# A change to a kernel

A Trainium2 kernel in raw Bass. Each change is traced through the code before it is run; then its result is given, and at the end why.

## The inputs

From the reference program:

~~~python
D_MODEL = 1024
BATCH = 1
SEQ = 256
DEPTH = 2
N_A_LAYERS = DEPTH // 2
N_B_LAYERS = DEPTH - N_A_LAYERS
LRU_WIDTH = D_MODEL * 3 // 2
LRU_BLOCKS = 16
LRU_BLOCK_W = LRU_WIDTH // LRU_BLOCKS
CONV_WIDTH = 4
LRU_C = 8.0
N_Q_HEADS = 16
N_KV_HEADS = 2
GROUP = N_Q_HEADS // N_KV_HEADS
HEAD_DIM = 64
ATT_WIDTH = N_Q_HEADS * HEAD_DIM
WINDOW = 128
BLOCK = 128
EPS = 1e-6
DEPTH_2 = 1
N_HEADS_MOBA = 8
N_HEADS_SB = 8
D_MOBA = N_HEADS_MOBA * HEAD_DIM
D_SB = N_HEADS_SB * HEAD_DIM
MOBA_BLOCK = 256
MOBA_TOP_K = 3
Q_CHUNK = 128
ROPE_THETA = 500000.0
ROPE_DIM = HEAD_DIM // 4
D_FF = 2816
FFN_RES = 0.5
D_IN = 3 * D_MOBA + 3 * D_SB + 2 * D_MODEL
NEG = -1e30
_drawn_inputs = setup_inputs
def setup_inputs(seed=0):
    out = dict(first_inputs(seed))
    for name, value in second_inputs(seed + 1).items():
        if name != "x":
            out[name + "_2"] = value
    return out
def setup_inputs(seed=0):
    import zlib
    import numpy as np
    out = dict(_drawn_inputs(seed))
    spreads = {}
    factors = {'a_norm_g': 5.197,
     'a_gate_r_b': 8.0,
     'a_gate_i_b': 8.0,
     'kv_norm_g': 8.0,
     'k_norm_g': 8.0,
     'b_norm_g': 8.0,
     'q_norm_g': 8.0,
     'sinks': 41.343,
     'ffn1_norm_2': 21.744,
     'mix_norm_2': 21.824,
     'b_gate_2': 200.0,
     'ffn2_norm_2': 23.864}
    for name, (base, spread) in spreads.items():
        noise = np.random.default_rng([zlib.crc32(name.encode()), seed]).standard_normal(out[name].shape)
        drawn = base * np.exp(spread * noise) if base else spread * noise
        out[name] = __import__('jax').numpy.asarray(drawn.astype(out[name].dtype))
    for name, factor in factors.items():
        out[name] = (out[name] * factor).astype(out[name].dtype)
    return out
~~~

## The kernel

This version passes the check below. Parts that the changes do not touch are left out, as marked.

~~~python
from contextlib import ExitStack
import numpy as np
import concourse.bass as bass
from concourse import mybir
F32 = mybir.dt.float32
F32R = mybir.dt.float32r
I32 = mybir.dt.int32
ACT = mybir.ActivationFunctionType
ALU = mybir.AluOpType
AX = mybir.AxisListType
P = 128
T = 256
# ... lines 13 to 18 left out
LG = 4
# ... lines 20 to 30 left out
SC = T + P
# ... lines 32 to 46 left out
STACK = [(1, 0, 32, 0, 2, 0), (1, 96, 32, 0, 0, 96), (1, 32, 32, 1, 2, 0), (1, 64, 32, 1, 0, 96),
         (0, 0, 64, 0, 1, 0), (0, 64, 64, 1, 1, 0), (2, 64, 64, 0, 1, 64), (2, 0, 64, 1, 1, 64)]
C_X, C_G, C_AO, C_KV, C_Q, C_BG, C_BO, C_F1, C_D1 = 0, 6, 12, 18, 19, 23, 27, 31, 53
C_MIX, C_BR, C_WO, C_F2, C_D2, C_END = 64, 84, 88, 92, 114, 125
H_RI = [8, 12, 18, 22]
def half_of(chunk):
    return 2 * chunk + 2 * sum(h <= 2 * chunk + 2 * g for g, h in enumerate(H_RI))
# ... lines 54 to 62 left out
LAG = 4
# ... lines 64 to 88 left out
def gate_bank(c):
    return (4, 5, 0, 4, 5, 7)[c]
def mix_bank(c):
    return 7 if c == 6 else 4 + c % 2
def constants():
    c = np.zeros((P, N_CONST), np.float32)
    p = np.arange(P)[:, None]
    j = np.arange(P)[None, :]
    c[:, IDENT:IDENT + P] = p == j
    c[:, TRI:TRI + P] = p >= j
    k = np.arange(T)[None, :]
    dist = P + p - k
    c[:, DIST:DIST + T] = np.where((dist >= 0) & (dist < P), dist, np.float32(1e33))
    c[:, CMASK:CMASK + T] = np.where(dist >= 0, 0.0, -BIG)
    past = np.where(p < j, 0.0, -BIG)
    c[:, SBMASK:SBMASK + P] = past
    c[:, SBMASK + T:SBMASK + SC] = past
    c[:, FREQ:FREQ + ROT] = np.float32(500000.0) ** (-np.arange(ROT, dtype=np.float32) * np.float32(2.0) / np.float32(2 * ROT))
    return c
def build(nc, I, out):
    ctx = ExitStack()
    with ctx:
        def sb(name, shape, dt=F32):
            return ctx.enter_context(nc.sbuf_tensor(name, shape, dt))
        def sem(name):
            return ctx.enter_context(nc.semaphore(name))
        stage = sb("stage", [P, 2, 2, HALF])
        w_hi = sb("w_hi", [P, RING, HALF], F32R)
        w_lo = sb("w_lo", [P, RING, HALF], F32R)
        gate_st = sb("gate_st", [P, 2, 2, GATE_COLS])
        xres = sb("xres", [P, KD, T])
        acts = sb("acts", [P, 30, 2, T], F32R)
        a_hi, a_lo = acts[:, :, 0, :], acts[:, :, 1, :]
        arena = sb("arena", [P, 62, T])
        rows_n = sb("rows_n", [KD, P])
        rows_a = sb("rows_a", [ROWS_A, P])
        rows_b = sb("rows_b", [ROWS_B, P])
        par_n = sb("par_n", [P, KD])
        par_a = sb("par_a", [P, ROWS_A])
        par_b = sb("par_b", [P, ROWS_B])
        con = sb("con", [P, N_CONST])
        ones = sb("ones", [P, P])
        eps = sb("eps", [P, 1])
        pos = sb("pos", [P, TB], I32)
        angle = sb("angle", [P, 3, TB * ROT])
        sink = sb("sink", [P, NQ])
        cosine = sb("cosine", [P, TB, 2 * ROT])
        sine = sb("sine", [P, TB, 2 * ROT])
        half_pi = sb("half_pi", [P, 1])
        q_gain = sb("q_gain", [P, 1])
        lam = sb("lam", [P, 8, LT])
        n_ms = sb("n_ms", [P, TB])
        n_std = sb("n_std", [P, TB])
        n_rstd = sb("n_rstd", [P, TB])
        spread = sb("spread", [P, T])
        fin_gain = sb("fin_gain", [P, D])
        fin_ms, fin_ba = sb("fin_ms", [P, 4]), sb("fin_ba", [P, TB])
        head_sq = sb("head_sq", [P, 5 * 8])
        head_std = sb("head_std", [P, 5 * 8])
        head_inv = sb("head_inv", [P, 5 * 8])
        top = sb("top", [P, 2 * (NQ + NH)])
        ntop = sb("ntop", [P, 2 * (NQ + NH)])
        rsum = sb("rsum", [P, 2 * (NQ + NH)])
        rden = sb("rden", [P, 2 * (NQ + NH)])
        two = [ctx.enter_context(nc.psum_tensor(f"bank{2 * b}", [P, 2, 512], F32)) for b in range(4)]
        bank = [two[b // 2][:, b % 2, :] for b in range(8)]
        def tiles(t, n=1):
            return arena[:, t:t + n, :].rearrange("p t n -> p (t n)")
        flat = arena[:, :, :].rearrange("p t n -> p (t n)")
        SQ, XNF = 24, 32
        x_tok = tiles(48, 8).rearrange("p (b d) -> p b d", b=TB)
        x_rst = tiles(XNF, 8).rearrange("p (b d) -> p b d", b=TB)
        XB, GATE, RR, II, AA = 0, 12, 24, 36, 48
        gate_hi = tiles(GATE, 12).rearrange("p (g w n) -> p g w n", g=2, w=2)
        def stacked(g, m):
            n = 3 * g + m
            return acts[:, 20 + n // 2, n % 2, :]
        x_in, con_in = [sem(f"x_in{tb}") for tb in range(TB)], sem("con_in")
        xs_a, xs_d, xt_done, w_first, w_first_hi, ms_part = (
            sem(n) for n in ("xs_a", "xs_d", "xt_done", "w_first", "w_first_hi", "ms_part"))
# ... lines 169 to 175 stand in the diff
        std_ready, rstd_ready, rb_ready, rb_sb = sem("std_ready"), sem("rstd_ready"), sem("rb_ready"), sem("rb_sb")
        xn_ready, xh_ready, xl_ready = sem("xn_ready"), sem("xh_ready"), sem("xl_ready")
        xh_second = sem("xh_second")
        par_t, par_ready, lam_e, lam_step, lam_ready = (
            sem(n) for n in ("par_t", "par_ready", "lam_e", "lam_step", "lam_ready"))
        conv_b, conv_s, conv_x, xbh, xbl = sem("conv_b"), sem("conv_s"), sem("conv_x"), sem("xbh"), sem("xbl")
        ri_sig = sem("ri_sig")
        lru_a, lru_t, lru_aa, lru_m, lru_s, lru_bx, lru_b, lru_h, lru_silu = (
            sem(n) for n in ("lru_a", "lru_t", "lru_aa", "lru_m", "lru_s", "lru_bx", "lru_b", "lru_h", "lru_silu"))
        gate_raw, y_f, y_hi, y_lo = sem("gate_raw"), sem("y_f"), sem("y_hi"), sem("y_lo")
        qg_ready, sink_col = sem("qg_ready"), sem("sink_col")
        hn_inv = sem("hn_inv")
        v_raw, tok_raw = sem("v_raw"), sem("tok_raw")
        sq_add, sq_sum, sq_half = sem("sq_add"), sem("sq_sum"), sem("sq_half")
        q_raw, hn_sq, hn_sum, hn_std, hn_tok, hn_turn, hn_done = (
            sem(n) for n in ("q_raw", "hn_sq", "hn_sum", "hn_std", "hn_tok", "hn_turn", "hn_done"))
        bias_ready, s_done, s_max, s_neg, p_exp, den_inv, p_norm, p_last, t_done, t_out, o_done, o_out = (
            sem(n) for n in ("bias_ready", "s_done", "s_max", "s_neg", "p_exp", "den_inv", "p_norm", "p_last",
                             "t_done", "t_out", "o_done", "o_out"))
        ff_g, ff_u, m_val = sem("ff_g"), sem("ff_u"), sem("m_val")
        ff_low, ff_add, down_low = sem("ff_low"), sem("ff_add"), sem("down_low")
        silu_b, gate_up, yb_f, yb_hi, yb_lo = (sem(n) for n in ("silu_b", "gate_up", "yb_f", "yb_hi", "yb_lo"))
        ff_silu, ff_f, ff_hi, ff_lo = sem("ff_silu"), sem("ff_f"), sem("ff_hi"), sem("ff_lo")
        trig_s, trig_r, trig_abs, trig_ready = sem("trig_s"), sem("trig_r"), sem("trig_abs"), sem("trig_ready")
        m_raw, rope_a, rope_done = sem("m_raw"), sem("rope_a"), sem("rope_done")
        rope_turn, rope_out = sem("rope_turn"), sem("rope_out")
        z_done, z_sb, sb_abs, sb_exp, sb_ln, sp_done, c_done, d_done, w_exp = (
            sem(n) for n in ("z_done", "z_sb", "sb_abs", "sb_exp", "sb_ln", "sp_done", "c_done", "d_done", "w_exp"))
        sp_hi, sp_lo, tri_in = sem("sp_hi"), sem("sp_lo"), sem("tri_in")
        ym_hi, ym_lo, g_sig = sem("ym_hi"), sem("ym_lo"), sem("g_sig")
        br_done, mg_a, mg_b, mg_f, mg_hi, mg_lo = (
            sem(n) for n in ("br_done", "mg_a", "mg_b", "mg_f", "mg_hi", "mg_lo"))
        fin_acc, fin_sq, fin_g, fin_bias, fin_std, fin_inv = (
            sem(n) for n in ("fin_acc", "fin_sq", "fin_g", "fin_bias", "fin_std", "fin_inv"))
        fin_gain_in, fin_a, fin_d, out_done = sem("fin_gain_in"), sem("fin_a"), sem("fin_d"), sem("out_done")
        def source(n):
            for g, h in enumerate(H_RI):
                if n in (h, h + 1):
                    return (gate_st, gate_hi)[g // 2][:, g % 2, n - h, :], gate_in[g // 2], 16 * 2 * len(GATE_PIECES + GATE_AGAIN)
            chunk = next(c for c in range(C_END) if half_of(c) == n - n % 2)
            return stage[:, chunk % 2, n % 2, :], stage_in[2 * (chunk % 2) + n % 2], 16 * (chunk // 2 + 1)
        def each(t2):
            return t2.rearrange("p (t n) -> p t n", n=T)
        def wide(t3):
            return t3.rearrange("p t n -> p (t n)")
        def score_buf(n):
            at = 24 * T + n % (LAG + 1) * (SC + 2)
            return flat[:, at:at + SC + 2]
        def score_parts(n, sinks):
            s = score_buf(n)
            return [s[:, 0:P + sinks], s[:, P + 1:SC + 1 + sinks]]
        def prob_t(n):
            after = 24 * T + (LAG + 1) * (SC + 2)
            six = (after, after + SC, 59 * T, 59 * T + SC, 38 * T, 45 * T)
            at = six[n % 6]
            return flat[:, at:at + SC]
        def dist_bias(n):
            return tiles(53 + n % 6)
        def stick_z(n):
            return flat[:, 48 * T + n * SC:48 * T + (n + 1) * SC]
        def stick_sp(n):
            return flat[:, 24 * T + (n % 2) * SC:24 * T + (n % 2 + 1) * SC]
        def stick_two(n):
            two_parts = acts[:, 16 + 2 * (n % 2):18 + 2 * (n % 2), :, :].rearrange("p k s t -> p (k s t)")
            return two_parts[:, 0:SC], two_parts[:, SC:2 * SC]
        tri, all_ones = acts[:, 24, 0, 0:P], acts[:, 24, 0, P:T]
        def stick_ln(n):
            return flat[:, 27 * T + (n % 3) * SC:27 * T + (n % 3 + 1) * SC]
        def mix_tok(n):
            return tiles(48 + 2 * (n % 2), 2)
        def by_tok(n):
            return tiles(47) if n == 0 else tiles(36 + 2 * (n % 2), 2)
        def tok_sq(n):
            return tiles(49 + 2 * (n % 2), 1 if n == 0 else 2)
        def head_cols(n):
            return slice(8 * n, 8 * n + (4 if n == 0 else 8))
        k_twice = tiles(45, 2)
        ident = con[:, IDENT:IDENT + P]
        GAINS = [par_n[:, :]] + [par_b[:, g:g + KD] for g in (KV_G, B_G, F1_G, MIX_G, F2_G, FIN_G)]
        block = ctx.enter_context(nc.Block())
        @block.sync
        def _(sp):
            xt = I["x"].rearrange("o (b p) d -> p (o b) d", p=P)
            for tb in range(TB):
                sp.dma_start(x_tok[:, tb, :], xt[:, tb, :]).then_inc(x_in[tb], 16)
            def load(chunk, src, first=None):
                n = src.shape[1] // 2
                for h in range(2):
                    if first is not None:
                        sp.wait_ge(w_done, first + h)
                    sp.dma_start(stage[:, chunk % 2, h, :].rearrange("p (b n) -> p b n", b=n),
                                 src[:, h * n:(h + 1) * n, :]).then_inc(stage_in[2 * (chunk % 2) + h], 16)
            def col(w, j):
                return w.rearrange("(k p) n -> p k n", p=P)[:, :, bass.ds(j * T, T)]
            def row(w, j):
                return w[bass.ds(j * T, T), :].rearrange("(k p) n -> p k n", p=P)
            def split(chunk):
# ... lines 273 to 281 stand in the diff
                    with sp.Fori(0, turns) as i:
                        for b in range(2):
                            load(chunk + j + b, view(i * 2 + (j + b)), base + 2 * b + i * 4)
                    j += 2 * turns
                for r in range(j, n):
                    load(chunk + r, view(r), split(chunk + r - 2))
            def pairs(chunk, wa, wb):
                base = split(chunk - 2)
                with sp.Fori(0, DFF // T) as i:
                    load(chunk, col(wa, i), base + i * 4)
                    load(chunk + 1, col(wb, i), base + 2 + i * 4)
            def col_pairs(chunk, n, w):
                base = split(chunk - 2)
                with sp.Fori(0, n) as i:
# ... lines 296 to 301 stand in the diff
                                   (LAM, "a_lambda", LT)):
                sp.dma_start(rows_a[first:first + n, :], I[name].rearrange("o (k p) -> (o k) p", p=P))\
                    .then_inc(rows_a_in, 16)
            sp.dma_start(rows_a[CONV_W:CONV_W + CONV * LT, :],
                         I["a_conv_w"].rearrange("o c (k p) -> (o c k) p", p=P)).then_inc(rows_a_in, 16)
# ... lines 307 to 313 stand in the diff
            stream(C_BO, 4, lambda j: row(I["b_w_out"][0], j))
            pairs(C_F1, I["ffn1_w_gate_2"][0], I["ffn1_w_up_2"][0])
            stream(C_D1, 11, lambda j: row(I["ffn1_w_down_2"][0], j))
            col_pairs(C_MIX, 3, I["w_in_2"][0])
            stream(C_MIX + 6, 14, lambda j: col(I["w_in_2"][0], j + 6))
            stream(C_BR, 2, lambda j: row(I["w_branch_moba_2"][0], j))
            stream(C_BR + 2, 2, lambda j: row(I["w_branch_sb_2"][0], j))
            stream(C_WO, 4, lambda j: row(I["w_out_2"][0], j))
            pairs(C_F2, I["ffn2_w_gate_2"][0], I["ffn2_w_up_2"][0])
            stream(C_D2, 11, lambda j: row(I["ffn2_w_down_2"][0], j))
            o = out.rearrange("o (b p) (h n) -> (o b) h p n", p=P, h=2)
            for q in range(4):
                sp.wait_ge((fin_a, fin_d)[q % 2], q // 2 + 1)
                sp.dma_start(o[q // 2, q % 2], tiles(8 + 2 * q, 2)).then_inc(out_done, 16)
            sp.wait_ge(out_done, 64)
        @block.gpsimd
        def _(pool):
            pool.memset(ones[:, :], 1.0).then_inc(set_done, 1)
            pool.memset(eps[:, :], EPS).then_inc(set_done, 1)
# ... lines 333 to 345 stand in the diff
                    blocks = I[name][0].rearrange("(g b) i j -> b i g j", b=4)
# ... lines 347 to 360 stand in the diff
                    .then_inc(rows_b_in, 16)
            for first, name in ((KV_G, "kv_norm_g"), (FIN_G, "final_norm_2")):
                pool.dma_start(rows_b[first:first + KD, :], I[name].rearrange("(k p) -> k p", p=P))\
                    .then_inc(rows_b_in, 16)
            for h in range(2):
                pool.dma_start(rows_b[K_G:K_G + 1, h * HD:(h + 1) * HD], I["k_norm_g"].rearrange("(o d) -> o d", o=1))\
                    .then_inc(rows_b_in, 16)
                pool.dma_start(rows_b[Q_G:Q_G + 1, h * HD:(h + 1) * HD], I["q_norm_g"]).then_inc(rows_b_in, 16)
            pool.dma_start(con[:, P:N_CONST], I["constants"][:, P:N_CONST]).then_inc(con_in, 16)
# ... lines 370 to 378 stand in the diff
                pool.tensor_tensor(tiles(XB + 3 * g, 3), tiles(AA + 3 * g, 3), tiles(AA + 3 * g, 3), ALU.mult)\
                    .then_inc(lru_aa, 1)
            def square_sums(n):
                def plus(a, b, w):
                    pool.tensor_tensor(tiles(SQ + a, w), tiles(SQ + a, w), tiles(SQ + b, w), ALU.add).then_inc(sq_add, 1)
                pool.wait_ge(xl_ready, KD * (n + 2))
                pool.wait_ge(sq_ready, 4 * n)
                done = 3 * POOL_SUMS.index(n)
                plus(0, 2, 2)
                plus(4, 6, 2)
                pool.wait_ge(sq_add, done + 2)
                plus(0, 4, 2)
                pool.wait_ge(sq_add, done + 3)
                pool.tensor_tensor(tiles(SQ), tiles(SQ), tiles(SQ + 1), ALU.add).then_inc(sq_sum, 1)
            def normalise(n):
                pool.wait_ge(den_inv, n + 1)
                for q, s in enumerate(score_parts(n, 0)):
                    pool.tensor_scalar(s, s, rden[:, 2 * n + q:2 * n + q + 1], 1.0, ALU.mult, ALU.mult).then_inc(p_norm, 1)
            def sinks_beside(n):
                s = score_buf(n)
                pool.tensor_copy(s[:, P:P + 1], sink[:, n:n + 1])
                pool.tensor_copy(s[:, SC + 1:SC + 2], sink[:, n:n + 1]).then_inc(sink_col, 1)
            pool.wait_ge(con_in, 16)
            pool.wait_ge(hn_done, 1)
            pool.wait_ge(sink_in, 16)
            for r in range(-3, NQ + 2):
                if 0 <= r + 2 < NQ:
                    sinks_beside(r + 2)
                if r + 3 < NQ:
                    if r >= 3:
                        pool.wait_ge(s_max, 2 * (r - 2))
                    pool.tensor_scalar(dist_bias(r + 3), con[:, DIST:DIST + T], -SLOPES[r + 3], 1.0, ALU.mult, ALU.mult)\
                        .then_inc(bias_ready, 1)
                if 2 <= r < NQ:
                    normalise(r - 2)
            pool.dma_start(fin_gain[:, :], I["final_norm_2"].rearrange("(o d) -> o d", o=1).to_broadcast([P, D]))\
                .then_inc(fin_gain_in, 16)
            for h in range(NH):
                normalise(NQ + h)
                if h == 0:
                    pool.wait_ge(xl_ready, KD * 5)
                    pool.tensor_copy(tri, con[:, TRI:TRI + P]).then_inc(tri_in, 1)
                    pool.tensor_copy(all_ones, ones[:, :]).then_inc(tri_in, 1)
        @block.tensor
        def _(pe):
            SPLIT = ((w_hi, a_hi), (w_hi, a_lo), (w_lo, a_hi))
            def passes(dst, slot, c, k, start, stop):
                for n, (w, a) in enumerate(SPLIT):
                    mm = pe.matmul(dst, w[:, slot, c:c + P],
                                   a[:, k, :] if isinstance(k, int) else a[:, bass.ds(k, 1), :],
                                   start=start and n == 0, stop=stop and n == 2, skip_group_check=True)
                return mm
            def by_token(dst, slot, c, n, k, tb, start, stop):
                for i, (w, a) in enumerate(SPLIT):
                    mm = pe.matmul(dst, a[:, k, tb * P:(tb + 1) * P], w[:, slot, c:c + n],
                                   start=start and i == 0, stop=stop and i == 2, skip_group_check=True)
                return mm
            def turn_ahead(k):
                if k >= 2:
                    pe.wait_ge(xs_a, k // 2)
                pe.wait_ge(xs_d, k // 2 + 2)
                if k >= 3:
                    pe.wait_ge(xl_ready, k - 2)
                if k == 2:
                    pe.wait_ge(par_ready, 1)
                for tb in range(TB):
                    mm = pe.transpose(bank[5 + k % 3][:, tb * P:(tb + 1) * P], x_rst[:, tb, k * P:(k + 1) * P], ident)
                mm.then_inc(xt_done, 1)
            def col_half(chunk, h, b, first_tile=0, normed=None, ready=None, token=False):
                half = half_of(chunk) + h
                if chunk == C_X and h == 0:
                    pe.wait_ge(w_first, 1)
                else:
                    pe.wait_ge(w_done, half + 1 if ready is None else ready)
                for kk in range(4):
                    k = 4 * h + kk
                    if chunk == C_X:
                        if k == 2:
                            pe.wait_ge(w_done, 1)
                        if k < KD - 2:
# ... lines 459 to 470 left out
            def wide_half(chunk, h, p, normed=None, ready=None):
                half = half_of(chunk) + h
                pe.wait_ge(w_done, half + 1 if ready is None else ready)
                for kk in range(4):
# ... lines 475 to 477 left out
                    for m in range(2):
                        c = kk * T + m * P
                        pe.matmul(two[p][:, m, :], w_hi[:, half % RING, c:c + P], wide(acts[:, k, :, :]),
# ... lines 481 to 484 left out
            def token_piece(chunk, j, banks, normed=None):
                half = half_of(chunk) + j
# ... lines 487 to 494 left out
            def col_chunk(chunk, b, **kw):
                for h in range(2):
                    col_half(chunk, h, b, **kw)
            def row_half(chunk, h, k, acc=(0, 1, 2, 3), first=False, last=None, ready=None, later=None):
                half = half_of(chunk) + h
# ... lines 500 to 517 left out
                pe.wait_ge(x_ready, 20)
                for tb, h in TOKEN_BANKS:
                    for q in range(4):
                        pe.matmul(token_bank(tb, h)[:, q * P:(q + 1) * P], xres[:, 4 * h + q, tb * P:(tb + 1) * P], ident,
                                  is_transpose=True, start=q == 0, stop=False, skip_group_check=True)
                for c in range(10):
                    pe.wait_ge(ff_lo, first + c + 1)
                    for r in range(2):
                        half = half_of(c_down + c) + r
                        pe.wait_ge(w_done, half + 1)
                        for tb, h in TOKEN_BANKS:
                            mm = row_by_token(half, 8 + 2 * c + r, tb, h)
                        mm.then_inc(ring_free, 1)
                pe.wait_ge(ff_lo, first + 11)
                half = half_of(c_down + 10)
                pe.wait_ge(w_done, half + 2)
                for tb, h in TOKEN_BANKS:
                    row_by_token(half, 28, tb, h)
                    row_by_token(half + 1, 29, tb, h).then_inc(fin_acc, 1)
            def row_tail(chunk, k, acc=(0, 1, 2, 3), last=None):
                half = half_of(chunk)
                pe.wait_ge(w_done, half + 2)
                for b in range(4):
                    for h in range(2):
                        for m in (2 * b, 2 * b + 1):
                            mm = passes(bank[acc[b]][:, (m % 2) * T:(m % 2 + 1) * T], (half + h) % RING, m * P, k + h,
                                        False, h == 1)
                        if b == 3:
                            mm.then_inc(ring_free, 1)
                    if b < 3:
                        mm.then_inc(last, 1)
            def down_unit(half, k, m, start=False, stop=False):
                w, b = slice(m * P, (m + 1) * P), bank[down_bank(m)]
                both = wide(acts[:, k, :, :]) if isinstance(k, int) else acts[:, bass.ds(k, 1), :, :]
                high = a_hi[:, k, :] if isinstance(k, int) else a_hi[:, bass.ds(k, 1), :]
                pe.matmul(b[:, :], w_hi[:, half % RING, w], both, start=start, stop=False, skip_group_check=True)
                return pe.matmul(b[:, 0:T], w_lo[:, half % RING, w], high, start=False, stop=stop, skip_group_check=True)
            def mean_squares(n, b):
                pe.wait_ge(sq_sum, n)
                for tb in range(TB):
                    mm = pe.matmul(bank[b][:, tb:tb + 1], tiles(SQ)[:, tb * P:(tb + 1) * P], ones[:, 0:1],
                                   start=True, stop=True)
                mm.then_inc(ms_ready, 1)
            def roots(n, b):
                pe.wait_ge(rstd_ready, n + 1)
                for tb in range(TB):
                    mm = pe.matmul(bank[b][:, tb * P:(tb + 1) * P], n_rstd[:, tb:tb + 1].to_broadcast([P, P]),
                                   ident, start=True, stop=True)
                mm.then_inc(rb_ready, 1)
            def warm(n):
                for _ in range(n):
                    pe.matmul(bank[4][:, 0:P], ones[:, :], ones[:, :], start=True, stop=True)
            pe.wait_ge(set_done, 1)
            warm(WARM[0])
            pe.wait_ge(id_in, 16)
            pe.wait_ge(rows_n_in, 16)
            pe.transpose(bank[7][:, 0:KD], rows_n[:, :], con[0:KD, IDENT:IDENT + KD]).then_inc(par_t, 1)
            for tb in range(TB):
                pe.wait_ge(x_in[tb], 16)
                for m in range(KD):
                    c = (m % 2) * T + tb * P
                    mm = pe.transpose(bank[m // 2][:, c:c + P], x_tok[:, tb, m * P:(m + 1) * P], ident)
                    if tb == 1 and m % 2:
                        mm.then_inc(acc_done, 1)
            warm(WARM[1])
            turn_ahead(0)
            turn_ahead(1)
            def gates(g):
                banks = ((0, 1, 2), (3, 6, 7))[g % 2]
                pe.wait_ge(xbl, (3 * g + 2) // 2 + 1)
                if g == 1:
                    pe.wait_ge(par_ready, 2)
                if g >= 2:
                    pe.wait_ge(ri_sig, 2 * (g - 1))
                def place(w, m):
                    q = 3 * w + m
                    return bank[banks[q // 2]][:, (q % 2) * T:(q % 2 + 1) * T], q % 2 == 0
                for w in range(2):
                    half = H_RI[g] + w
                    pe.wait_ge(w_done, half + 1)
# ... lines 598 to 604 stand in the diff
                        dst, _ = place(w, m)
                        pe.matmul(dst, w_hi[:, half % RING, c:c + P], stacked(g, m), start=False, stop=False,
                                  skip_group_check=True)
                        mm = pe.matmul(dst, w_lo[:, half % RING, c:c + P], stacked(g, m), start=False, stop=True,
                                       skip_group_check=True)
                    mm.then_inc(ring_free, 1)
            for c in range(6):
                if c == 1:
                    pe.wait_ge(par_ready, 1)
                if c >= 2:
                    pe.wait_ge(conv_x, 2 * (c - 1))
                col_chunk(C_X + c, 4 + c % 2, normed=0)
                if c == 0:
                    pe.wait_ge(rows_a_in, 16 * 5)
                    pe.transpose(bank[7][:, 0:ROWS_A], rows_a[:, :], con[0:ROWS_A, IDENT:IDENT + ROWS_A])\
                        .then_inc(par_t, 1)
                if c == 3:
                    pe.wait_ge(x_ready, 4)
                if c in (3, 4):
                    gates(c - 3)
            pe.wait_ge(conv_x, 10)
            for c in range(6):
                if c == 1:
                    pe.wait_ge(conv_x, LT)
                if c == 3:
                    pe.wait_ge(ri_sig, 2 * LG)
                if c in (3, 4):
                    pe.wait_ge(gate_raw, c - 2)
                col_chunk(C_G + c, gate_bank(c))
                if c < 2:
                    gates(2 + c)
                if c == 3:
                    pe.wait_ge(rows_b_in, 16 * 11)
                    pe.transpose(bank[6][:, 0:ROWS_B], rows_b[:, :], con[0:ROWS_B, IDENT:IDENT + ROWS_B])\
                        .then_inc(par_t, 1)
            pe.wait_ge(gate_raw, 3)
            for c in range(5):
                for h in range(2):
                    pe.wait_ge(y_lo, (2 * c + h) // 3 + 1)
                    row_half(C_AO + c, h, 8 + 2 * c + h, first=c == 0 and h == 0)
            pe.wait_ge(y_lo, LG)
            row_tail(C_AO + 5, 18, last=acc_done)
            def head_turn(n):
                pe.wait_ge(hn_tok, n + 1)
                if n >= 2:
                    pe.wait_ge(hn_done, n - 1)
                src = k_twice if n == 0 else by_tok(n)
                for m in range(2):
                    for tb in range(TB):
                        mm = pe.transpose(bank[turn_bank(n)][:, m * T + tb * P:m * T + (tb + 1) * P],
                                          src[:, tb * T + m * P:tb * T + (m + 1) * P], ident)
                mm.then_inc(hn_turn, 1)
            def swa_half(j):
                s, h = divmod(j, 2)
                if h == 0 and s >= 3:
                    last = {3: 1, 4: 0}.get(s, s - 1)
                    if last < 5:
                        pe.wait_ge(tok_raw, last + 1)
                    else:
                        pe.wait_ge(q_raw, last - 4)
                    if last == 0:
                        pe.wait_ge(v_raw, 2)
                if s == 0:
                    col_half(C_KV, h, 4, first_tile=8, normed=1, token=True)
                else:
                    col_half(C_KV + s, h, swa_bank(s), normed=2 if s == 1 else None, token=s < 5)
            pe.wait_ge(con_in, 16)
            for j in range(10):
                swa_half(j)
                if j == 3:
                    mean_squares(1, 2)
                if j == 4:
                    roots(1, 3)
                for n in HEAD_TURN.get(j, ()):
                    head_turn(n)
            def scores_of_two(n, q, k, t):
                if n < NQ:
                    pe.wait_ge(hn_done, 2 + n // 4)
                if n == NQ:
                    pe.wait_ge(s_max, 2 * NQ)
# ... lines 685 to 699 left out
            def turn(n):
# ... lines 701 to 709 left out
                for c in range(3):
                    at = c * P + (c > 0)
                    mm = pe.transpose(bank[2 + n % 2][:, c * P:(c + 1) * P], p[:, at:at + P], ident)
# ... lines 713 to 769 left out
            def ffn(n, c_pair, c_down, normed):
                first = n * (FT // 2)
                def pair(j, i=0, normed=None):
# ... lines 773 to 786 left out
                pair(0, normed=normed)
                pair(1)
                pair(2)
                with pe.Fori(0, (FT // 2 - 3) // 2) as i:
                    pair(3, i)
                    pair(4, i)
# ... lines 793 to 803 left out
                for part in ((4, 5, 6, 7), (0, 1, 2, 3)):
                    if part[0] == 0:
                        pe.wait_ge(ff_add, FT)
                    for h in range(2):
                        for m in part:
                            mm = down_unit(base + h, 8 + h, m, start=h == 0)
                        if part[0] == 0:
# ... lines 811 to 956 left out
        def _(act):
# ... lines 958 to 1048 left out
            gate_end = {H_RI[g] + 1: g for g in range(LG)}
# ... lines 1050 to 1061 left out
            for n in range(half_of(C_G + 2)):
# ... lines 1063 to 1111 left out
            def silu(c):
# ... lines 1113 to 1115 left out
                else:
                    act.wait_ge(ring_free, half_of(C_G + c) + 2)
# ... lines 1118 to 1186 left out
            def softmax_exp(n, sinks):
# ... lines 1188 to 1190 left out
                for q, s in enumerate(score_parts(n, sinks)):
                    at = slice(2 * n + q, 2 * n + q + 1)
                    e = f(s, s, ACT.Exp, bias=ntop[:, at], accum_out=rsum[:, at])
# ... lines 1194 to 1241 left out
            def ffn(n, c_pair, c_down):
                first, base = n * (FT // 2), half_of(c_pair) + 4
                def pair(j, i=0):
# ... lines 1245 to 1270 left out
                for j in range(3):
                    pair(j)
                with act.Fori(0, (FT // 2 - 3) // 2) as i:
                    pair(3, i)
                    pair(4, i)
# ... lines 1276 to 1293 left out
            def mix_values(c):
# ... lines 1295 to 1300 left out
                for tb in range(TB):
                    at = 20 * T + tb * 512 + (c % 2) * T
                    v = f(flat[:, at:at + T], bank[4 + c % 2][:, tb * T:(tb + 1) * T], ACT.Identity,
# ... lines 1304 to 1363 left out
            for i, (t, n) in enumerate(MERGED):
# ... lines 1365 to 1398 left out
        def _(dve):
# ... lines 1400 to 1513 left out
            def xb_lo(c):
                dve.wait_ge(xbh, c + 1)
                low(8 + 2 * c, tiles(XB + 2 * c, 2), 2).then_inc(xbl, 1)
# ... lines 1517 to 1556 left out
            def gate_out(c):
                dve.wait_ge(ring_free, half_of(C_G + c) + 2)
                dve.tensor_copy(tiles(GATE + 2 * c, 2), bank[gate_bank(c)][:, :]).then_inc(gate_raw, 1)
            for n in range(half_of(C_G + 2)):
                if n - 1 in x_end:
                    xb_lo(x_end[n - 1])
                if n in (half_of(C_G) + 2, half_of(C_G + 1) + 2):
                    gate_out((n - half_of(C_G)) // 4)
# ... lines 1565 to 1701 left out
            def masked_max(n, bias, floor):
# ... lines 1703 to 1706 left out
                for q, (c, w) in enumerate(((0, P), (P, T))):
# ... lines 1708 to 1733 left out
            def normalise_last(n):
                dve.wait_ge(den_inv, n + 1)
                for q, s in enumerate(score_parts(n, 0)):
# ... lines 1737 to 1790 left out
            def angles():
# ... lines 1792 to 1804 left out
                for part in TURN_PARTS:
                    step(dve.scalar_tensor_tensor(r, turns, -part, r, ALU.mult, ALU.add))
                dve.tensor_scalar(r, r, -PI_LOW, PI_LOW, ALU.max, ALU.min).then_inc(trig_r, 1)
            def ffn(n, c_pair, c_down):
                first, base = n * (FT // 2), half_of(c_pair) + 4
                def pair(j, i=0):
# ... lines 1811 to 1850 left out
                    else:
                        at = bass.ds(i * 4 + (8 + 2 * j), 2)
                        dve.tensor_tensor(a_lo[:, at, :], each(hid), a_hi[:, at, :].bitcast(F32), ALU.subtract)\
                            .then_inc(ff_lo, 1)
                for j in range(3):
                    pair(j)
                with dve.Fori(0, (FT // 2 - 3) // 2) as i:
                    pair(3, i)
                    pair(4, i)
# ... lines 1860 to 2063 left out
~~~

## The check

Each version is built for the chip and then run in the instruction-level simulator with its race detector on. The run must end, and the outputs must be finite and agree with the reference within bounds. A version can fail by a data race, a semaphore race, a deadlock, NaN or inf, wrong values, a read of memory that it has not written, or a refusal by the build. The simulator fills memory that was never written with NaN and refuses most reads of bytes that still belong to an earlier tile.

## Change 1, to the kernel above

~~~diff
--- before.py
+++ after.py
@@ -169,7 +169,7 @@
         rows_n_in, rows_a_in, rows_b_in = sem("rows_n_in"), sem("rows_a_in"), sem("rows_b_in")
         pos_in, sink_in, id_in = sem("pos_in"), sem("sink_in"), sem("id_in")
         stage_in = [sem(f"stage_in{q}") for q in range(4)]
-        gate_in, stack_done = [sem("gate_in0"), sem("gate_in1")], sem("stack_done")
+        gate_in, stack_in = [sem("gate_in0"), sem("gate_in1")], [sem(f"stack_in{g}") for g in range(LG)]
         set_done = sem("set_done")
         hi_done, w_done, ring_free = sem("hi_done"), sem("w_done"), sem("ring_free")
         acc_done, x_ready, sq_ready, ms_ready = sem("acc_done"), sem("x_ready"), sem("sq_ready"), sem("ms_ready")
@@ -273,9 +273,6 @@
                 return half_of(chunk) + 1
             def stream(chunk, n, view):
                 j = 0
-                while j < n and chunk + j < C_G + 3:
-                    load(chunk + j, view(j), split(chunk + j - 2) if chunk + j >= 2 else None)
-                    j += 1
                 turns = (n - j) // 2
                 if turns > 1:
                     base = split(chunk + j - 2)
@@ -296,6 +293,10 @@
                     for b in range(2):
                         load(chunk + b, w.rearrange("(k p) n -> p k n", p=P)[:, 4 * b:4 * b + 4, bass.ds(i * (2 * T), 2 * T)],
                              base + 2 * b + i * 4)
+            def stack(g):
+                sp.wait_ge(xbl, (3 * g + 2) // 2 + 1)
+                for m, p, n, part, k, at in STACK:
+                    sp.dma_start(stacked(g, m)[p:p + n, :].bitcast(F32), acts[at:at + n, 8 + 3 * g + k, part, :].bitcast(F32)).then_inc(stack_in[g], 16)
             w_in, w_out = I["a_w_in"][0], I["a_w_out"][0]
             load(C_X, col(w_in, 0))
             for first, name, n in ((CONV_B, "a_conv_b", LT), (BR, "a_gate_r_b", LT), (BI, "a_gate_i_b", LT),
@@ -307,7 +308,15 @@
             load(C_X + 1, col(w_in, 1))
             for j in range(2, 6):
                 load(C_X + j, col(w_in, j), split(C_X + j - 2))
-            stream(C_G, 6, lambda j: col(w_in, j + 6))
+            stack(0)
+            load(C_G, col(w_in, 6), split(C_G - 2))
+            stack(1)
+            load(C_G + 1, col(w_in, 7), split(C_G - 1))
+            load(C_G + 2, col(w_in, 8), split(C_G))
+            stack(2)
+            load(C_G + 3, col(w_in, 9), split(C_G + 1))
+            stack(3)
+            stream(C_G + 4, 2, lambda j: col(w_in, j + 10))
             stream(C_AO, 6, lambda j: row(w_out, j))
             stream(C_KV, 1, lambda j: col(I["w_kv"], j))
             stream(C_Q, 8, lambda j: col(I["b_w_in"][0], j))
@@ -333,13 +342,6 @@
             pool.memset(half_pi[:, :], float(np.pi / 2)).then_inc(set_done, 1)
             pool.memset(gate_st[:, :, :, :], 0.0).then_inc(set_done, 1)
             pool.memset(tiles(GATE, 12), 0.0).then_inc(set_done, 1)
-            def stack(g):
-                pool.wait_ge(xbl, (3 * g + 2) // 2 + 1)
-                for i, (m, p, n, part, k, at) in enumerate(STACK):
-                    if g or i:
-                        pool.wait_ge(stack_done, len(STACK) * g + i)
-                    pool.tensor_copy(stacked(g, m)[p:p + n, :], acts[at:at + n, 8 + 3 * g + k, part, :].bitcast(F32))\
-                        .then_inc(stack_done, 1)
             for pair, place in enumerate((gate_st, gate_hi)):
                 pool.wait_ge(set_done, 4 + pair)
                 for w, name in enumerate(("a_gate_r_w", "a_gate_i_w")):
@@ -347,14 +349,11 @@
                     for b, r, n, p, c in GATE_PIECES:
                         pool.dma_start(place[p:p + n, :, w, c:c + LB], blocks[b, r:r + n, 2 * pair:2 * pair + 2, :])\
                             .then_inc(gate_in[pair], 16)
-                if pair == 1:
-                    stack(0)
                 for w, name in enumerate(("a_gate_r_w", "a_gate_i_w")):
                     blocks = I[name][0].rearrange("(g b) i j -> b i g j", b=4)
                     for b, r, n, p, c, j0, jn in GATE_AGAIN:
                         pool.dma_start(place[p:p + n, :, w, c:c + jn],
                                        blocks[b, r:r + n, 2 * pair:2 * pair + 2, j0:j0 + jn]).then_inc(gate_in[pair], 16)
-            stack(1)
             for first, name, n in ((F1_G, "ffn1_norm_2", KD), (MIX_G, "mix_norm_2", KD), (F2_G, "ffn2_norm_2", KD),
                                    (B_GATE, "b_gate_2", 2 * KD), (B_G, "b_norm_g", KD)):
                 pool.dma_start(rows_b[first:first + n, :], I[name].rearrange("o (k p) -> (o k) p", p=P))\
@@ -370,9 +369,6 @@
             pool.dma_start(pos[:, :], I["positions_2"].rearrange("o (b p) -> p (o b)", p=P),
                            allow_slow_non_contiguous=True).then_inc(pos_in, 16)
             pool.dma_start(sink[:, :], I["sinks"].to_broadcast([P, NQ])).then_inc(sink_in, 16)
-            stack(2)
-            stack(3)
-            pool.wait_ge(stack_done, len(STACK) * LG)
             for g in range(LG):
                 pool.wait_ge(lru_a, g + 1)
                 pool.wait_ge(lru_bx, g + 1)
@@ -598,7 +594,7 @@
                     for m, c in enumerate(GATE_MAIN):
                         dst, first = place(w, m)
                         passes(dst, half % RING, c, 8 + 3 * g + m, first, False)
-                pe.wait_ge(stack_done, len(STACK) * (g + 1))
+                pe.wait_ge(stack_in[g], 16 * len(STACK))
                 for w in range(2):
                     half = H_RI[g] + w
                     for m, c in enumerate(GATE_REST):
~~~

### Trace

1. Hunks in order.
 - Semaphores: `stack_done` goes; `stack_in[0..3]` arrive.
 - `stream`: the unrolled `while` for chunks below `C_G + 3` goes.
 - `sp`: a new `stack(g)` of eight SBUF-to-SBUF DMAs, from `acts` tiles 8..19 into `stacked(g, m)` (tiles 20..25).
 - `sp`: the six `C_G` loads are written out, with `stack(0..3)` among them.
 - `pool`: the old `stack` definition goes, with its four calls and the final `stack_done` wait.
 - `pe` in `gates(g)`: the wait becomes `stack_in[g] >= 16 * len(STACK)`.

2. Semaphore count. The printed `sem(...)` calls add up to about 144, and the change adds three, giving about 147. The Trainium skill gives 256 hardware semaphores per NeuronCore, of which some are reserved. This likely closes.

3. Loads. Before the change, `stream(C_G, 6, ...)` unrolled j = 0, 1, 2 with `split(chunk + j - 2)`. Then `turns = (6-3)//2 = 1`, so r = 3, 4, 5 went through the `range` loop with the same formula. Now C_G uses `split(C_G - 2)`, then C_G+1 `split(C_G - 1)`, C_G+2 `split(C_G)` and C_G+3 `split(C_G + 1)`. Columns are 6, 7, 8 and 9. `stream(C_G + 4, 2, j + 10)` has turns = 1 and loads columns 10 and 11 with `split(C_G+2)` and `split(C_G+3)`. Every other `stream` call starts at 12 or more, above C_G + 2 = 8, so the removed `while` never ran there. The loads are identical.

4. Shapes and coverage. For m = 0 the destinations are partitions 0..63 and 64..127; for m = 2 they are 64..127 and 0..63; for m = 1 they are 0, 96, 32 and 64, each of 32. All 128 partitions of every stacked tile are written once, with no overlap. The index n = 3g+m runs 0..11, so tile 20 + n//2 runs 20..25. Sources are tile 8+3g+k with k ≤ 2, up to 19. Source partitions `at:at+n` end at 128 at most. Each row is 256 contiguous words in one partition. In bounds.

5. Operand legality. A DMA from `sp` is HWDGE, where the Trainium skill (DMA page) says a cast is not available and a float32r destination always casts. Both sides here carry `.bitcast(F32)`, so the dtypes are equal and no cast happens. The old `tensor_copy` wrote F32R; is rounding lost? The sources `a_hi` and `a_lo` are themselves F32R storage, written as such by `low` and its high counterpart, so the bytes copied already have that form. Whether the builder wants a matmul's float32r operand to have a producer that writes float32r is not stated by the Trainium skill. That stays a residual risk rather than a finding.

6. Who writes the sources first? `stack(g)` waits `xbl >= (3g+2)//2 + 1`: 2, 3, 5, 6. `xb_lo(c)` writes tiles 8+2c and 9+2c, so for g = 0 tiles 8..10 need c = 0, 1 (2 increments); g = 1 needs tiles 11..13, c ≤ 2 (3); g = 2 needs 14..16, c ≤ 4 (5); g = 3 needs 17..19, c ≤ 5 (6). The high half is covered too, because `xb_lo` begins with `dve.wait_ge(xbh, c + 1)`. Closed by that line.

7. Completion. Each `stack_in[g]` receives only its own 8 × 16 = 128, and PE waits for 128. The skill says only the full count means all data landed; here the target is the whole total, so overlapping increments of eight DMAs cannot satisfy it early. A shared semaphore across groups would have been the danger, but there is one per group. No semaphore race.

8. Do the new waits on `sp` close a cycle? Half numbers: `half_of(4)=10`, `half_of(5)=14`, C_G = 16, C_G+1 = 20, C_G+2 = 24; the gate halves are 8-9, 12-13, 18-19, 22-23. The gate halves come from `pool` DMAs, not from the SP stage.
 - `stack(0)` stands after the C_X+5 load, which waits w_done 7 and 8. It needs `xb_lo(1)`, derived from chunk C_X+1 (halves 2, 3). Staged halves reach 15.
 - The C_G load waits w_done 11 and 12; PE may first have to free halves 8-9, which needs `stack_in[0]`, already issued.
 - `stack(1)` needs c = 2 (halves 4, 5), with halves to 17 staged.
 - C_G+1 waits 15 and 16; C_G+2 waits 17 and 18. These need at most `gates(1)`, whose DMAs are issued before C_G+1.
 - `stack(2)` needs c = 4 (halves 10, 11), with halves to 25 staged.
 - C_G+3 waits 21 and 22, so half 21. At most `gates(2)` must have freed 18-19, and `stack(2)` is before it.
 - `stack(3)` needs c = 5 (halves 14, 15).

9. The DVE loop could block earlier: `gate_out` is called at n = 18 and n = 22. At 18 it waits `ring_free` 18, which needs C_G through PE and so `gates(1)`; `stack(1)` waits behind a load at w_done 12, already passed. At 22 it waits `ring_free` 22, which needs `gates(2)`; `stack(2)` stands behind C_G+2, needing w_done 18, and iterations 0..21 have passed. `xb_lo(4)` must in any case come before that `gate_out`, since `gates(2)` itself waits xbl 5. The contents of `x_end` and the size of RING are left out, but C_G+1 (20, 21) is loaded before `stack(2)` is reached. No cycle is visible.

10. Waits lost on `pool`. The old code waited xbl 6 and all stacks before `tiles(XB + 3g, 3)` was overwritten with AA·AA. Can that write now overtake a read of XB by `xb_lo`? The write waits `lru_a` and `lru_bx` at g+1. The lines that raise them are left out; by name they follow the sigmoids of `gates(g)`. `gates(g)` still begins with `pe.wait_ge(xbl, (3 * g + 2) // 2 + 1)`, which covers tiles 3g..3g+2 including the shared one (tile 2 at g = 0 is in c = 1). The order survives through PE.

11. Other removed pacing on `pool`: `GATE_AGAIN` DMAs for pair 1, the `rows_b` DMAs, `con`, `pos` and `sink` now go earlier. Their printed destinations are dedicated tensors or `gate_hi`. For `gate_hi` the memset wait `set_done, 4 + pair` still stands before the first piece, and pair 0 already issued `GATE_AGAIN` directly behind `GATE_PIECES`. The `gate_in` totals are unchanged.

12. Later reuse. Tiles 8..19 are later rewritten with y (read by `row_half(..., 8 + 2 * c + h)`). The DMA reads must end first. y of group g depends on the LRU of group g, hence on the second part of `gates(g)`, which follows `pe.wait_ge(stack_in[g], 16 * len(STACK))`. DMAs of group g read only that group's three tiles. Destinations 20..25 are read only by `gates`, and `tri` in tile 24 is written much later, after `xl_ready, KD * 5`. Before `stack`, SP carries the same xbl evidence the pool carried, so the first write there is no less ordered.

13. Weighing. The riskiest new access is the SP DMA that reads hi and lo tiles and writes tiles PE consumes; it is closed by `sp.wait_ge(xbl, ...)` ahead and `pe.wait_ge(stack_in[g], 128)` behind. The residual doubts are a builder rule on float32r producers and the left-out `x_end`. A pass is forecast.

Verdict before the run: it passes the check (chance of passing: 77 in 100).

### Result

The version passed the check. It also gave the right result on a Trainium2 chip.

## Why change 1 passed

A near version failed with a semaphore race:

~~~text
SemaphoreRace: SP (I-93) increments semaphore 121:stack_done from 128 to 144 and is not ordered after PE (I-1158)'s wait for it >= 128, which can be met by SP (I-80) (incremented it to 16), SP (I-81) (incremented it to 32), SP (I-82) (incremented it to 48), SP (I-83) (incremented it to 64), SP (I-84) (incremented it to 80), SP (I-85) (incremented it to 96), SP (I-86) (incremented it to 112), SP (I-87) (incremented it to 128) and also by SP (I-81) (incremented it to 32), SP (I-82) (incremented it to 48), SP (I-83) (incremented it to 64), SP (I-84) (incremented it to 80), SP (I-85) (incremented it to 96), SP (I-86) (incremented it to 112), SP (I-87) (incremented it to 128) and this update: on  [cut]
~~~

From that version to this one:

~~~diff
--- before.py
+++ after.py
@@ -170,5 +170,5 @@
         pos_in, sink_in, id_in = sem("pos_in"), sem("sink_in"), sem("id_in")
         stage_in = [sem(f"stage_in{q}") for q in range(4)]
-        gate_in, stack_done = [sem("gate_in0"), sem("gate_in1")], sem("stack_done")
+        gate_in, stack_in = [sem("gate_in0"), sem("gate_in1")], [sem(f"stack_in{g}") for g in range(LG)]
         set_done = sem("set_done")
         hi_done, w_done, ring_free = sem("hi_done"), sem("w_done"), sem("ring_free")
@@ -297,5 +297,5 @@
                 sp.wait_ge(xbl, (3 * g + 2) // 2 + 1)
                 for m, p, n, part, k, at in STACK:
-                    sp.dma_start(stacked(g, m)[p:p + n, :].bitcast(F32), acts[at:at + n, 8 + 3 * g + k, part, :].bitcast(F32)).then_inc(stack_done, 16)
+                    sp.dma_start(stacked(g, m)[p:p + n, :].bitcast(F32), acts[at:at + n, 8 + 3 * g + k, part, :].bitcast(F32)).then_inc(stack_in[g], 16)
             w_in, w_out = I["a_w_in"][0], I["a_w_out"][0]
             load(C_X, col(w_in, 0))
@@ -595,5 +595,5 @@
                         dst, first = place(w, m)
                         passes(dst, half % RING, c, 8 + 3 * g + m, first, False)
-                pe.wait_ge(stack_done, 16 * len(STACK) * (g + 1))
+                pe.wait_ge(stack_in[g], 16 * len(STACK))
                 for w in range(2):
                     half = H_RI[g] + w
~~~

The handoff of the stacked tiles to PE could most easily have broken. Eight DMAs from `sp` write each group, and a DMA's increments may arrive in any order against those of another DMA. The lines that keep it right are `.then_inc(stack_in[g], 16)` and `pe.wait_ge(stack_in[g], 16 * len(STACK))`: each semaphore receives exactly 8 × 16 = 128 in all, so only the completion of all eight meets the wait.

The near version differs only there. It counted all groups on `stack_done`, and PE waited for `16 * len(STACK) * (g + 1)`. The message shows SP I-80 to I-87 meeting 128, or I-81 to I-87 with I-93 in place of I-80. I-93 is likely group 1's first DMA. The waits on `sp` before it, `w_done` and `xbl`, place it neither after PE's wait nor after the increments that the wait counts, so PE could read while I-80's slice was missing.

The rule comes from the message and from the Trainium skill's DMA page: DMAs in flight that share one semaphore can fill each other's count. In the kernel before the change, `pool.wait_ge(stack_done, len(STACK) * g + i)` made each copy wait for the earlier ones. The near version on a chip: not run.

The trace in hindsight. The forecast was right. Step 7 decided it: one semaphore per group, with the wait equal to its whole total, and it named "A shared semaphore across groups" as the danger, which is the near version's fault.

Step 12 is false in "Destinations 20..25 are read only by `gates`": `row_by_token(half, 8 + 2 * c + r, tb, h)` with c up to 9, then tiles 28 and 29, reads tiles 8 to 29 later. This is harmless, since `gates` has by then waited for all four groups. Step 1 is false in "the six `C_G` loads are written out": four are, and the last two still go through `stream(C_G + 4, 2, ...)`, as step 3 says.

Step 5's doubt about float32r producers is settled only for these SBUF-to-SBUF copies within `acts`: the build accepted the bitcast DMAs. Steps 8 and 9 rested on the left-out `x_end` and RING, step 10 on the left-out raisers of `lru_a` and `lru_bx`; the pass shows no deadlock or race there.

To carry over. When copies chained by waits on a compute engine become several DMAs from one queue, check that each group's completion semaphore can receive no increment from a later group that is ordered neither after the reader's wait nor after the increments which that wait counts, and that the wait equals the full total up to that group.
